# A change to a kernel

A Trainium2 kernel in raw Bass. Each change is traced through the code before it is run; then its result is given, and at the end why.

## The inputs

From the reference program:

~~~python
D_MODEL = 1024
BATCH = 1
SEQ = 512
DEPTH = 1
GLA_HEADS = 4
GLA_DK = 128
GLA_DV = 128
GLA_RANK = 16
GLA_TAU = 16.0
GLA_CHUNK = 64
CONV_CH = D_MODEL // 2
CONV_K = 3
SWA_Q_HEADS = 8
SWA_KV_HEADS = 2
SWA_HEAD_DIM = 64
SWA_WINDOW = 128
D_FF = 2816
FFN_CONV_K = 3
N_BRANCH = 3
EPS = 1e-6
MIX_SIZES = (
    GLA_HEADS * GLA_DK,
    GLA_HEADS * GLA_DK,
    GLA_HEADS * GLA_DV,
    GLA_HEADS * GLA_DV,
    GLA_RANK,
    CONV_CH,
    CONV_CH,
    CONV_CH,
    SWA_Q_HEADS * SWA_HEAD_DIM,
    SWA_KV_HEADS * SWA_HEAD_DIM,
    SWA_KV_HEADS * SWA_HEAD_DIM,
    N_BRANCH * D_MODEL,
)
D_IN_TOTAL = sum(MIX_SIZES)
DEPTH_2 = 2
ATTN_HEADS = 8
ATTN_HEAD_DIM = 64
ATTN_WIDTH = ATTN_HEADS * ATTN_HEAD_DIM
IDX_HEADS = 4
IDX_HEAD_DIM = 64
MAX_TOPK = 256
Q_BLOCK = 128
HGRN_HEADS = 4
HGRN_KEY_DIM = 128
HGRN_VAL_DIM = 128
HGRN_F_WIDTH = HGRN_HEADS * HGRN_KEY_DIM
HGRN_WIDTH = HGRN_HEADS * HGRN_VAL_DIM
HGRN_CHUNK = 64
D_FF_2 = -(-8 * D_MODEL // (3 * 256)) * 256
def setup_inputs(seed=0):
    out = dict(first_inputs(seed))
    for name, value in second_inputs(seed + 1).items():
        if name != "x":
            out[name + "_2"] = value
    return out
def setup_inputs(seed=0):
    import zlib
    import numpy as np
    out = dict(_drawn_inputs(seed))
    spreads = {}
    factors = {'gla_b_alpha': 8.0,
     'gla_norm_g': 7.172,
     'swa_sinks': 8.0,
     'g_ffn': 3.686,
     'norm_mix_2': 5.458,
     'norm_ffn_2': 4.767,
     'q_norm_2': 8.0,
     'k_norm_2': 8.0,
     'hgrn_norm_2': 8.0,
     'hgrn_lower_bound_2': 6.152}
    for name, (base, spread) in spreads.items():
        noise = np.random.default_rng([zlib.crc32(name.encode()), seed]).standard_normal(out[name].shape)
        drawn = base * np.exp(spread * noise) if base else spread * noise
        out[name] = __import__('jax').numpy.asarray(drawn.astype(out[name].dtype))
    for name, factor in factors.items():
        out[name] = (out[name] * factor).astype(out[name].dtype)
    return out
~~~

## The kernel

This version passes the check below. Parts that the changes do not touch are left out, as marked.

~~~python
from contextlib import ExitStack
import concourse.bass as bass
from concourse import mybir
import numpy as np
F32 = mybir.dt.float32
F32R = mybir.dt.float32r
I32 = mybir.dt.int32
U8 = mybir.dt.uint8
ALU = mybir.AluOpType
ACT = mybir.ActivationFunctionType
AX = mybir.AxisListType.X
P = 128
T = 512
NT = T // P
# ... lines 15 to 17 left out
H = 4
MIX = 512
# ... lines 20 to 29 left out
HD = 64
LAYERS = 2
TOPK = 128
LEVELS = 7
# ... lines 34 to 55 left out
K_ID, K_BLK, K_ROT, K_CAUS, K_DIST, K_INV = 0, 128, 256, 384, 512, 768
N_CONST = 769
N_SUM = LEVELS + 2
class Semaphores:
    def __init__(self, sem):
# ... lines 61 to 74 left out
        self.hi_done = sem("hi_done")
        self.lo_done = sem("lo_done")
        self.pair_full = sem("pair_full")
# ... lines 78 to 91 left out
        self.scale_done = sem("scale_done")
# ... lines 93 to 98 stand in the diff
        self.ln_done = sem("ln_done")
# ... lines 100 to 108 left out
        self.lev_ready = sem("lev_ready")
# ... lines 110 to 130 left out
        self.pv_read = sem("pv_read")
# ... lines 132 to 134 left out
        self.rope_done = sem("rope_done")
# ... lines 136 to 149 left out
        self.dve_chain = sem("dve_chain")
class Place:
    def __init__(self):
# ... lines 153 to 158 stand in the diff
        r0, nk = rows or (0, w.shape[0] // P)
        v = w[r0 * P:(r0 + nk) * P, :].rearrange("(k p) n -> p k n", p=P)
        width = 256 if nk > 4 or rows else 512
        out.append((v[:, :, c0:c0 + width], nk, width))
# ... lines 163 to 204 left out
CORE_UNITS = NT * H // 2
# ... lines 206 to 208 left out
SIDE_POST_1 = (4, 8)
# ... lines 210 to 216 stand in the diff
assert sum(SIDE_POST_2) + SIDE_SPARSE[0] + sum(SIDE_SPARSE[1]) == MERGE_STEPS
LEVEL_ENDS = (1, 3, 6)
SLOPES = [2.0 ** -(h + 1) for h in range(AH)]
LOW_PIECE = 512
BARE_MIX_1, BARE_CONV, BARE_MIX_2, BARE_FFN = 2, 4, 4, 2
SHADOW = {(2, False): (2, 6), (4, False): (2, 2, 2, 2), (4, True): (0, 1, 2, 2, 3)}
def core_steps(total, unit, slot):
    second = 2 if total >= 5 * CORE_UNITS else 1
    return (1, second, share(total - (3 + second) * CORE_UNITS, CORE_UNITS, unit), 1, 1)[slot]
def share(total, parts, i):
    return total * (i + 1) // parts - total * i // parts
def build_program(nc, a, out):
    panels = weight_panels(a)
    n_panels = len(panels)
    ctx = ExitStack()
    with ctx:
        def sb(name, shape, dt=F32):
# ... lines 234 to 239 left out
        raw = [sb(f"raw{i}", [P, 2048]) for i in range(3)]
        wh = [sb(f"wh{i}", [P, 2048], F32R) for i in range(3)]
        tmp = [sb(f"tmp{i}", [P, 2, T]) for i in range(4)]
        const = sb("const", [P, N_CONST])
# ... lines 244 to 251 left out
        small = sb("small", [P, 64])
        cosT = sb("cosT", [P, T])
        sinT = sb("sinT", [P, T])
# ... lines 255 to 258 left out
        ident, blk, rot = const[:, K_ID:K_ID + P], const[:, K_BLK:K_BLK + P], const[:, K_ROT:K_ROT + P]
        causal = const[:, K_CAUS:K_CAUS + P]
        dist = const[:, K_DIST:K_DIST + 2 * P]
        psum = ctx.enter_context(nc.psum_tensor("psum", [P, 8, T], F32))
        pair = [psum[:, 0:2, :], psum[:, 2:4, :]]
        X = [psum[:, 4 + b, :] for b in range(4)]
        X4 = psum[:, 4:8, :]
        arena = (nc.sbuf_base + 31) // 32 * 32
        def at(name, kib, shape, dt=F32):
            return nc.alloc_sbuf_tensor_at(name, shape, dt, offset=arena + int(kib * 1024))
        wl = [nc.alloc_sbuf_tensor_at(f"wl{i}", [P, 2048], F32R, offset=ring + 8192 * i) for i in range(3)]
# ... lines 270 to 290 left out
        sk = at("sk", 57, [P, 2, T])
# ... lines 292 to 294 left out
        av = at("av", 65, [P, NT, MIX])
        iq = at("iq", 73, [P, 2, T])
        ik = at("ik", 77, [P, T])
        qk_pair = [aq[:, 0:2, :], aq[:, 2:4, :], ak[:, 0:2, :], ak[:, 2:4, :]]
# ... lines 299 to 306 left out
        silu1 = at("silu1", 12, [P, 2, T])
        bias2 = at("bias2", 42, [P, 3 * P])
        bias3 = at("bias3", 20, [P, 4 * P])
# ... lines 310 to 316 stand in the diff
        early = [at(f"early{i}", 24 + 4 * i, [P, 2, T]) for i in range(2)]
# ... lines 318 to 331 left out
        mrow = at("mrow", 51, [P, (N_SUM + LEVELS + 3) * P])
        posi = at("posi", 61, [P, T], I32)
        assert arena + 79 * 1024 <= nc.sbuf_usable_end, (arena, nc.sbuf_usable_end)
        S = Semaphores(lambda name: ctx.enter_context(nc.semaphore(name)))
        x_in = [S.x_in0, S.x_in1]
        raw_in = [S.raw_in0, S.raw_in1, S.raw_in2]
# ... lines 338 to 343 stand in the diff
                self.at = {}
            def up(self, sem, by=1):
                self.at[sem.name] = self.at.get(sem.name, 0) + by
                return self.at[sem.name]
        def take_on(side, steps):
            for _ in range(steps):
                next(side)
# ... lines 351 to 363 left out
        def wview(t, p):
            nk, width = panels[p][1:3]
            return t[p % 3][:, 0:nk * width].rearrange("p (k n) -> p k n", k=nk)
        @block.tensor
        def _(pe):
            t = Turns()
            n = Place()
            mm = nc.tensor.matmul
            def panel():
                pe.wait_ge(S.lo_done, n.p + 1)
                n.p += 1
                return wview(wh, n.p - 1), wview(wl, n.p - 1)
            def new_pair():
                if n.q >= 2:
                    pe.wait_ge(pair_free[n.q % 2], n.q // 2)
                n.q += 1
# ... lines 380 to 389 stand in the diff
                    ins = mm(dst, x, y, start=first and i == 0, stop=last and i == len(todo) - 1)
                return ins
            def project(xh, xl, offsets=(0, P), w=None):
                h, l = w or panel()
                dst = new_pair()
                nk = h.shape[1]
                if n.fresh:
# ... lines 397 to 404 left out
                    ins.then_inc(S.pair_full, 1)
# ... lines 406 to 472 left out
            def core(side, total, logs=0):
# ... lines 474 to 482 left out
                values = n.q - 1
# ... lines 484 to 490 stand in the diff
                    if u == 0:
                        take_on(side, core_steps(total, u, 0))
# ... lines 493 to 517 left out
                    for i in range(2):
                        h = 2 * hp + i
                        ins = mm(X[1][:, i * P:(i + 1) * P], gk[:, h, tok], gq[:, h, tok], start=True, stop=True)
                    for l in range(LEVELS):
                        pe.wait_ge(S.lev_ready, t.up(S.lev_ready))
                        for i in range(2):
                            ins = mm(level_scores(l)[:, i, :, :], dec[:, i, l, :], odd_blocks(dec[:, i, l, :], l),
# ... lines 525 to 534 stand in the diff
                        pe.wait_ge(pair_free[values % 2], values // 2 + 1)
                    for i in range(2):
                        h = 2 * hp + i
                        ins = mm(X[0][:, i * P:(i + 1) * P], gv[:, m, h * P:(h + 1) * P], attT[:, i, :], start=True, stop=(m == 0))
# ... lines 539 to 549 left out
            def core_chunked(side, total):
# ... lines 551 to 554 left out
                    ins.then_inc(S.lg_T, 1)
# ... lines 556 to 562 stand in the diff
                        take_on(side, core_steps(total, u, 0))
# ... lines 564 to 582 left out
                    for c0, keys, queries in ((0, C_LEVEL, C_LEVEL), (2 * P, C_KEY, C_QUERY)):
                        pe.wait_ge(S.lev_ready, t.up(S.lev_ready))
                        for i in range(2):
# ... lines 586 to 593 stand in the diff
                    if u == 0:
                        pe.wait_ge(pair_free[values % 2], values // 2 + 1)
                    for i in range(2):
                        h = 2 * hp + i
                        ins = mm(X[0][:, i * P:(i + 1) * P], gv[:, m, h * P:(h + 1) * P], attT[:, i, :], start=True, stop=(m == 0))
# ... lines 599 to 628 left out
            def attention(q, kof, vof, blocks, side, first_steps, side_steps, indexed=False):
# ... lines 630 to 664 left out
                for i, (m, p) in enumerate(HEAD_PAIRS):
# ... lines 666 to 673 left out
                    if i + 2 < len(HEAD_PAIRS):
# ... lines 675 to 681 stand in the diff
                for j in range(2):
                    dst = new_pair()
                    for i in range(2):
                        half = slice(HD * i, HD * (i + 1))
                        ins = mm(dst[:, i, 0:(m + 1) * P], iq[half, j, m * P:(m + 1) * P], ik[half, 0:(m + 1) * P],
                                 start=True, stop=True)
                    ins.then_inc(S.pair_full, 1)
# ... lines 689 to 717 left out
            def side_core_1():
                for _ in range(9):
                    yield from project(uh, ul)
                dst = new_pair()
                pe.wait_ge(S.sv_copied, 1)
                for m in range(NT):
# ... lines 724 to 756 stand in the diff
                yield
# ... lines 758 to 795 left out
            attention(sq, lambda h: sk[HD * (h % 2):HD * (h % 2 + 1), h // 4, :],
# ... lines 797 to 802 stand in the diff
                opening(BARE_MIX_2, final=(l == 0))
                if l == 0:
# ... lines 805 to 811 stand in the diff
                side = merge(0)
                indexed_post(side, SIDE_POST_2)
                attention(aq, lambda h: ak[HD * (h % 2):HD * (h % 2 + 1), h // 2, :],
# ... lines 815 to 820 stand in the diff
            for i in range(2 * NT):
# ... lines 822 to 825 left out
                    ins = nc.tensor.transpose(X[i % 4][:, c * P:(c + 1) * P], xT[:, 4 * half + c, m * P:(m + 1) * P], ident)
# ... lines 827 to 837 stand in the diff
                        sp.dma_start(xtok[:, :, cols], a["x"][0].rearrange("(n p) d -> p n d", p=P)[:, :, cols]).then_inc(x_in[half], 16)
                if p == 2:
                    sp.dma_start(mrow[:], a["c_masks"]).then_inc(S.masks_in, 16)
                    sp.dma_start(posi[:], a["positions_2"].partition_broadcast(P)).then_inc(S.masks_in, 16)
            for n in range(NT):
# ... lines 843 to 859 stand in the diff
            n = Place()
            fn = nc.scalar.activation
            def ahead(end=n_panels, done=0):
                while n.hi < end and (n.hi < 3 or panel_end[n.hi - 3] < n.q + done):
                    p = n.hi
# ... lines 865 to 876 stand in the diff
                    dst = dst.rearrange("p (b x) c -> p b x c", b=2)
                act.wait_ge(S.pair_full, n.q)
                fn(dst, src, ACT.Copy, **kw).then_inc(pair_free[(n.q - 1) % 2], 1)
                ahead()
                yield
            def wait_steps(k):
                for _ in range(k):
                    yield
            def passed(steps):
                yield from wait_steps(steps - 1)
# ... lines 887 to 889 left out
            def full():
# ... lines 891 to 894 left out
                act.wait_ge(S.pair_full, n.q)
# ... lines 896 to 966 left out
            def core(scale, side, total):
                def copy_logs(u):
                    act.wait_ge(S.lg_T, t.up(S.lg_T))
                    fn(lth[:, u % 2, :, :], X[0][:, 0:2 * P].rearrange("p (h f) -> p h f", h=2), ACT.Copy,
# ... lines 971 to 976 stand in the diff
# ... lines 977 to 979 left out
                    if u + 1 < CORE_UNITS:
                        copy_logs(u + 1)
# ... lines 982 to 989 stand in the diff
                    act.wait_ge(S.lg_T, t.up(S.lg_T))
                    fn(lth[:, u % 2, :, :], X[0][:, 0:2 * P].rearrange("p (h f) -> p h f", h=2), ACT.Copy,
# ... lines 992 to 997 stand in the diff
                       scale=-1.0).then_inc(S.dec_done, 1)
                    if u + 1 < CORE_UNITS:
                        copy_logs(u + 1)
# ... lines 1001 to 1008 stand in the diff
# ... lines 1009 to 1011 left out
            def inverse_root(y):
# ... lines 1013 to 1023 stand in the diff
                act.wait_ge(S.g_prod, t.up(S.g_prod))
                nc.scalar.copy(brh[0][:, 2 * j:2 * j + 2, :], tmp[3][:]).then_inc(S.b_hi, 1)
            def core_post(side, side_steps):
                act.wait_ge(S.out_read, t.up(S.out_read, CORE_UNITS))
                for j in range(2):
# ... lines 1029 to 1035 left out
                    logarithm(tmp[2][:], tmp[1][:])
# ... lines 1037 to 1047 stand in the diff
                    mean_square(tmp[1][:], X4[:, 0:2, :], 1.0 / P, S.g_mean)
                    act.wait_ge(S.g_mean, t.up(S.g_mean))
                    logarithm(tmp[2][:], tmp[1][:])
# ... lines 1051 to 1062 stand in the diff
                inverse_root(tmp[2][:]).then_inc(S.g_root, 1)
# ... lines 1064 to 1169 left out
            def side_core_1():
# ... lines 1171 to 1176 left out
                for j in range(2):
                    yield from evict(sq[:, 2 * j:2 * j + 2, :], scale=HD ** -0.5)
# ... lines 1179 to 1184 stand in the diff
                src = next_pair()
                act.wait_ge(S.pair_full, n.q)
                fn(sv[:].rearrange("p m c -> p (m c)"), src[:, 0, :], ACT.Copy).then_inc(pair_free[(n.q - 1) % 2], 1)
                ahead()
                yield
            def side_core_2():
                def squared(j):
                    src = next_pair()
# ... lines 1193 to 1199 stand in the diff
                    act.wait_ge(S.pair_full, n.q)
                    if j > 0:
# ... lines 1202 to 1211 stand in the diff
                yield from passed(2)
# ... lines 1213 to 1232 stand in the diff
                yield
                yield from evict(av[:, :, 256:512], 256)
                yield from wait_steps(3)
                act.wait_ge(S.out_read, t.up(S.out_read, CORE_UNITS - 1))
# ... lines 1237 to 1255 left out
            for r, src in ((V_QN, a["q_norm_2"]), (V_KN, a["k_norm_2"])):
                for half in range(2):
                    loads.append((vrow[r:r + LAYERS, HD * half:HD * (half + 1)], src))
            assert len(loads) == N_LOADS
            for dst, src in loads:
# ... lines 1261 to 1270 stand in the diff
            finish(passed(1))
            finish(evict(gq[:, 0:2, :], scale=P ** -0.5))
            act.wait_ge(S.setup_done, 1)
            fn(sinT[:], tmp[3][:, 0, :], ACT.Sin)
            fn(cosT[:], tmp[3][:, 1, :], ACT.Sin)
            fn(small[:, 1:5], small[:, 11:15], ACT.Sigmoid)
            fn(small[:, 5:9], small[:, 15:19], ACT.Sigmoid).then_inc(S.trig_done, 1)
# ... lines 1278 to 1295 left out
            for l in range(LAYERS):
# ... lines 1297 to 1327 left out
                if l == 0:
                    act.wait_ge(S.scale_cols, 1)
                for j in range(2):
                    if l == 0:
                        src = next_pair()
                        act.wait_ge(S.pair_full, n.q)
# ... lines 1334 to 1345 left out
                n.merged = 0
# ... lines 1347 to 1352 stand in the diff
            n = Place()
            v = nc.vector
            def next_pair():
                n.q += 1
                return pair[(n.q - 1) % 2]
            def wait_steps(k):
                for _ in range(k):
                    yield
            def passed(steps):
                yield from wait_steps(steps - 1)
                next_pair()
                yield
            def low(dst, src, high, sem=S.dve_chain):
                v.tensor_tensor(dst, src, high.bitcast(F32), ALU.subtract).then_inc(sem, 1)
                dve.wait_ge(sem, t.up(sem))
            def gather(s, final=False, first=False):
                dve.wait_ge(S.n_square, t.up(S.n_square))
                for b in range(2 if final else 1):
                    a = tmp[(s + 2) % 4] if first else tmp[s % 2 + 2 * b]
                    signal = S.dve_chain if final and b == 0 else S.n_part
                    if s == 0:
                        v.tensor_tensor(sqsum[:, b, :], a[:, 0, :], a[:, 1, :], ALU.add).then_inc(signal, 1)
# ... lines 1375 to 1397 left out
            def roots(g, bare, final=False, turns=None):
                dve.wait_ge(S.n_root, t.up(S.n_root))
                first = scale1 if final else scale
# ... lines 1401 to 1571 left out
            def attention(blocks, sink, side, first_steps, side_steps, selection=None):
# ... lines 1573 to 1600 left out
                def back(i):
                    st = stat[:, 8 * (i % 2):8 * (i % 2) + 8]
                    dve.wait_ge(S.prob_done, t.up(S.prob_done))
                    if sink:
                        v.tensor_tensor(st[:, 4:6], st[:, 4:6], st[:, 6:8], ALU.add).then_inc(S.dve_chain, 1)
# ... lines 1606 to 1608 left out
                    v.tensor_copy(inverse[:].rearrange("p (e d) -> p e d", e=2),
                                  st[:, 0:2].unsqueeze(2).to_broadcast([P, 2, HD])).then_inc(S.inverted, 1)
                    dve.wait_ge(S.inverted, t.up(S.inverted))
                def out(i):
# ... lines 1613 to 1617 left out
                    v.tensor_tensor(o, o, X[3][:, P:2 * P], ALU.mult).then_inc(S.pv_read, 1)
# ... lines 1619 to 1630 stand in the diff
                    if i + 2 < len(HEAD_PAIRS):
# ... lines 1632 to 1639 left out
            def halve(s):
                dve.wait_ge(S.m_hi, t.up(S.m_hi))
                v.scalar_tensor_tensor(ul[:, 2 * s:2 * s + 2, :], merged[:, 2 * s:2 * s + 2, :], 0.5,
                                       uh[:, 2 * s:2 * s + 2, :].bitcast(F32), ALU.mult, ALU.subtract).then_inc(S.m_lo, 1)
# ... lines 1644 to 1729 left out
            def score_keys(m):
                sc = scores[m - 1]
                for j in range(2):
                    next_pair()
                    dve.wait_ge(pair_free[(n.q - 1) % 2], (n.q - 1) // 2 + 1)
                    for i in range(2):
                        r, wt = index_tiles(m)[j][:, i, :], iw[:, m, 2 * j + i:2 * j + i + 1]
                        signal = S.i_scored if m == 1 and i + j == 2 else S.dve_chain
                        if i + j == 0:
                            v.tensor_scalar(sc, r, wt, None, ALU.mult).then_inc(signal, 1)
                        else:
                            v.scalar_tensor_tensor(sc, r, wt, sc, ALU.mult, ALU.add).then_inc(signal, 1)
                        dve.wait_ge(signal, t.up(signal))
                own = sc[:, m * P:]
                v.tensor_tensor(own, own, causal, ALU.add).then_inc(S.dve_chain, 1)
                dve.wait_ge(S.dve_chain, t.up(S.dve_chain))
# ... lines 1746 to 1759 left out
            def side_core_1():
                w = lambda k, ch: vec[:, V_CONV + 4 * k + ch:V_CONV + 4 * k + ch + 1]
                for j in range(2):
# ... lines 1763 to 1770 left out
                    dve.wait_ge(S.pair_full, n.q)
# ... lines 1772 to 1781 left out
                    dve.wait_ge(S.pair_full, n.q)
# ... lines 1783 to 1790 left out
                yield from wait_steps(3)
# ... lines 1792 to 1817 stand in the diff
                    v.tensor_tensor(qk_pair[j], qk_pair[j], tmp[3][:], ALU.mult).then_inc(S.r_normed, 1)
# ... lines 1819 to 1821 left out
                dve.wait_ge(S.pair_full, n.q)
                v.tensor_copy(ik[0:HD, :], src[0:HD, 0, :])
                v.tensor_copy(ik[HD:P, :], src[0:HD, 0, :])
                v.tensor_copy(iwT, src[HD:HD + 4, 0, :]).then_inc(pair_free[(n.q - 1) % 2], 1)
                dve.wait_ge(pair_free[(n.q - 1) % 2], (n.q - 1) // 2 + 1)
                yield
                v.tensor_tensor(ikcos[:], ik[:], cosT[:], ALU.mult).then_inc(S.dve_chain, 1)
# ... lines 1829 to 1831 left out
                next_pair()
# ... lines 1833 to 1844 stand in the diff
                dve.wait_ge(pair_free[queries % 2], queries // 2 + 1)
                v.tensor_tensor(iq[:], iq[:], cosT[:].unsqueeze(1).to_broadcast([P, 2, T]), ALU.mult).then_inc(S.dve_chain, 1)
                dve.wait_ge(S.dve_chain, t.up(S.dve_chain))
                v.tensor_tensor(iq[:], iq[:], tmp[2][:], ALU.add).then_inc(S.rope_done, 1)
                dve.wait_ge(S.rope_done, t.up(S.rope_done))
                yield
                next_pair()
# ... lines 1852 to 1858 stand in the diff
                    yield
# ... lines 1860 to 1862 left out
                score_keys(1)
# ... lines 1864 to 1870 left out
                take_on(selection, SELECT_CORE[1])
# ... lines 1872 to 1881 stand in the diff
            dve.wait_ge(S.dve_chain, t.up(S.dve_chain))
# ... lines 1883 to 1898 left out
            v.tensor_tensor(small[:, 32:40], vec[:, V_GFIN:V_GFIN + DC], vec[:, V_NMIX:V_NMIX + DC], ALU.mult).then_inc(S.dve_chain, 1)
# ... lines 1900 to 1918 left out
            dve.wait_ge(S.pair_full, n.q)
# ... lines 1920 to 1926 left out
            v.tensor_copy(pairmask[:].rearrange("p l t -> p (l t)"),
                          mrow[:, N_SUM * P:(N_SUM + LEVELS + 1) * P]).then_inc(S.dve_chain, 1)
            dve.wait_ge(S.dve_chain, t.up(S.dve_chain))
            v.tensor_copy(chunkmask[:], mrow[:, (N_SUM + LEVELS + 1) * P:(N_SUM + LEVELS + 2) * P]).then_inc(S.dve_chain, 1)
# ... lines 1931 to 1935 left out
            v.tensor_tensor(small[:, 11:15], lb1, lb0, ALU.subtract).then_inc(S.dve_chain, 1)
            dve.wait_ge(S.dve_chain, t.up(S.dve_chain))
            v.tensor_tensor(small[:, 15:19], lb0, lb1, ALU.subtract).then_inc(S.dve_chain, 1)
            dve.wait_ge(S.dve_chain, t.up(S.dve_chain))
# ... lines 1940 to 1945 stand in the diff
            v.tensor_scalar(angle, tmp[2][:, 0, :], const[:, K_INV:K_INV + 1], None, ALU.mult).then_inc(S.dve_chain, 1)
            dve.wait_ge(S.dve_chain, t.up(S.dve_chain))
            v.tensor_scalar(turns, angle, 1.0 / (2 * np.pi), MAGIC, ALU.mult, ALU.add).then_inc(S.dve_chain, 1)
            dve.wait_ge(S.dve_chain, t.up(S.dve_chain))
            v.tensor_scalar(turns, turns, MAGIC, None, ALU.subtract).then_inc(S.dve_chain, 1)
            dve.wait_ge(S.dve_chain, t.up(S.dve_chain))
            for part in TWO_PI:
                v.scalar_tensor_tensor(angle, turns, -part, angle, ALU.mult, ALU.add).then_inc(S.dve_chain, 1)
# ... lines 1954 to 1958 left out
            v.scalar_tensor_tensor(turns, angle, float(np.pi / 2), turns, ALU.add, ALU.add).then_inc(S.dve_chain, 1)
# ... lines 1960 to 1985 left out
            for l in range(LAYERS):
                opened = roots(gain_first if l == 0 else gains(V_NMIX + DC * l), BARE_MIX_2, l == 0)
                for j in range(2):
# ... lines 1989 to 1993 left out
                    else:
                        full()
                        dve.wait_ge(pair_free[(n.q - 1) % 2], (n.q - 1) // 2 + 1)
                        for i in range(2):
# ... lines 1998 to 2000 left out
                            v.tensor_scalar(ta[:, i, :], ta[:, i, :], span, lo, ALU.mult, ALU.add).then_inc(signal, 1)
                            dve.wait_ge(signal, t.up(signal))
                        for i in range(2):
                            c = 2 * j + i
                            span = small[:, 5 + c:6 + c]
# ... lines 2006 to 2009 left out
# ... lines 2010 to 2022 stand in the diff
# ... lines 2023 to 2027 left out
                dve.wait_ge(S.pair_full, n.q)
                selection = select_all()
# ... lines 2030 to 2095 left out
~~~

## The check

Each version is built for the chip and then run in the instruction-level simulator with its race detector on. The run must end, and the outputs must be finite and agree with the reference within bounds. A version can fail by a data race, a semaphore race, a deadlock, NaN or inf, wrong values, a read of memory that it has not written, or a refusal by the build. The simulator fills memory that was never written with NaN and refuses most reads of bytes that still belong to an earlier tile.

## Change 1, to the kernel above

~~~diff
--- before.py
+++ after.py
@@ -93,6 +93,7 @@
         self.scale_T = sem("scale_T")
         self.scale_cols = sem("scale_cols")
         self.g_mean = sem("g_mean")
+        self.turned = sem("turned")
         self.alpha_done = sem("alpha_done")
         self.soft_done = sem("soft_done")
         self.decay_up = sem("decay_up")
@@ -153,6 +154,7 @@
         self.p = self.q = self.hi = self.merged = 0
         self.fresh = 0
         self.bare = 0
+        self.hold = None
 def weight_panels(a):
     out = []
     def cols(w, c0, rows=None):
@@ -210,7 +212,7 @@
 SIDE_POST_2 = (2, 4)
 SIDE_WINDOW = (1, [7, 9, 9, 10])
 SIDE_SPARSE = (2, [4] * NT)
-SELECT_CORE, SELECT_POST = (8, 8), 9
+SELECT_CORE, SELECT_POST = (8, 8), 5
 HEAD_PAIRS = [(m, p) for m in range(NT) for p in range(AH // 2)]
 SELECT_LATE = ((NT - 1) * TOPK // 8 - sum(SELECT_CORE) - SELECT_POST, (NT - 1) * AH // 2 - 1)
 assert sum(SIDE_POST_1) + SIDE_WINDOW[0] + sum(SIDE_WINDOW[1]) == 2 * MERGE_STEPS
@@ -310,7 +312,6 @@
         iwT = at("iwT", 65, [P, T])[HD:HD + 4, :]
         ikcos = at("ikcos", 67, [P, T])
         qksq = at("qksq", 69, [P, 2, T])
-        rot_gain = [const[:, K_DIST + i * P:K_DIST + (i + 1) * P] for i in range(2)]
         prob = [tmp[0], tmp[1]]
         probT = [tmp[2][:], at("probT1", 18, [P, 2, 2 * T])[:, :, 0:T]]
         merged = at("merged", 32, [P, DC, T])
@@ -338,6 +339,7 @@
         pair_free = [S.pair_free0, S.pair_free1]
         panel_end = [0] * n_panels
         low_after = {}
+        turn_after = {}
         block = ctx.enter_context(nc.Block())
         class Turns:
             def __init__(self):
@@ -380,10 +382,6 @@
                 return pair[(n.q - 1) % 2]
             def ended():
                 return sum(1 for end in panel_end if end)
-            def hold_lows(first, sem):
-                for p in range(first, ended()):
-                    if p + 3 < n_panels:
-                        low_after[p + 3] = (sem, t.at[sem.name])
             def products(dst, terms, first, last):
                 todo = [xy for h, l, r, q in terms for xy in ((h, r), (h, q), (l, r))]
                 for i, (x, y) in enumerate(todo):
@@ -484,7 +482,6 @@
                 if n.fresh:
                     pe.wait_ge(n.fresh, t.up(n.fresh, DC))
                     n.fresh = 0
-                free = ended() - 1
                 for u in range(CORE_UNITS):
                     m, hp = u // 2, u % 2
                     tok = slice(m * P, (m + 1) * P)
@@ -525,10 +522,8 @@
                                      start=True, stop=True)
                         if l in LEVEL_ENDS:
                             ins.then_inc(S.att_done, 1)
-                    hold_lows(free, S.lev_ready)
                     take_on(side, core_steps(total, u, 2))
                     take_on(side, core_steps(total, u, 3))
-                    free = ended()
                     pe.wait_ge(S.pairs_done, t.up(S.pairs_done))
                     pe.wait_ge(S.kdt_done, t.up(S.kdt_done))
                     if u == 0:
@@ -556,7 +551,6 @@
                 pe.wait_ge(S.lg_ready, t.up(S.lg_ready))
                 turn_logs(0)
                 values = n.q - 1
-                free = ended() - 1
                 for u in range(CORE_UNITS):
                     m, hp = u // 2, u % 2
                     if u == 0:
@@ -586,8 +580,6 @@
                             ins = mm(X[3][:, c0 + i * P:c0 + (i + 1) * P], cdec[:, i, keys, :], cdec[:, i, queries, :],
                                      start=True, stop=True)
                     ins.then_inc(S.att_done, 1)
-                    hold_lows(free, S.lev_ready)
-                    free = ended()
                     take_on(side, core_steps(total, u, 2) + core_steps(total, u, 3))
                     pe.wait_ge(S.pairs_done, t.up(S.pairs_done))
                     pe.wait_ge(S.kdt_done, t.up(S.kdt_done))
@@ -675,7 +667,6 @@
                         qk(i + 2)
                 pe.wait_ge(S.pt_read, t.up(S.pt_read))
                 pv(len(HEAD_PAIRS) - 1)
-                pe.wait_ge(S.pv_read, t.up(S.pv_read))
                 pe.wait_ge(S.logit_done, t.up(S.logit_done))
                 finish(side)
             def index(m):
@@ -724,33 +715,23 @@
                     ins = nc.tensor.transpose(dst[:, 0, m * P:(m + 1) * P], tmp[0][:, 0, m * P:(m + 1) * P], ident)
                 ins.then_inc(S.pair_full, 1)
                 yield
-            def turn(src, by):
-                dst = new_pair()
-                for i in range(src.shape[1]):
-                    ins = mm(dst[:, i, :], by, src[:, i, :], start=True, stop=True)
-                ins.then_inc(S.pair_full, 1)
             def side_core_2():
                 yield from project(uh, ul, (0,))
                 yield from project(uh, ul)
-                queries = n.q - 1
+                turn_after[n.p - 1] = (-1, n.q - 1)
                 dst = new_pair()
-                mm(dst[:, 0, :], rot, ik[:], start=True, stop=True)
                 for m in range(NT):
                     ins = nc.tensor.transpose(dst[:, 1, 4 * m:4 * m + 4], iwT[:, m * P:(m + 1) * P], ident[HD:HD + 4, HD:HD + 4])
                 ins.then_inc(S.pair_full, 1)
-                pe.wait_ge(pair_free[queries % 2], queries // 2 + 1)
-                turn(iq, rot)
                 yield
                 for j in range(4):
                     yield from project(uh, ul)
-                    mine = n.q - 1
+                    turn_after[n.p - 1] = (j, n.q - 1)
                     dst = new_pair()
                     pe.wait_ge(S.squared, t.up(S.squared))
                     for i in range(2):
                         ins = mm(dst[:, i, :], blk, qksq[:, i, :], start=True, stop=True)
                     ins.then_inc(S.pair_full, 1)
-                    pe.wait_ge(pair_free[mine % 2], mine // 2 + 1)
-                    turn(qk_pair[j], rot_gain[j // 2])
                     yield
                 yield from project_tokens()
                 index(1)
@@ -797,6 +778,7 @@
                       lambda h, b: sv[:, b, HD * (h // 4):HD * (h // 4 + 1)], lambda m: (max(m - 1, 0), m + 1),
                       side, *SIDE_WINDOW)
             finish(merge(2))
+            pe.wait_ge(S.pv_read, t.up(S.pv_read))
             output()
             ffn(BARE_CONV)
             for l in range(LAYERS):
@@ -805,7 +787,7 @@
                     pe.wait_ge(S.scale_done, 1)
                     for m in range(NT):
                         ins = nc.tensor.transpose(X[2][:, m * P:(m + 1) * P], scale[:, m * P:(m + 1) * P], ident)
-                    ins.then_inc(S.scale_T, 1)
+                    mm(X[3][:, 0:5], rot, small[:, 45:50], start=True, stop=True).then_inc(S.scale_T, 1)
                 for _ in range(2):
                     finish(project_tokens(xh=vh, xl=vl) if l == 0 else project_tokens())
                 core(side_core_2(), SIDE_CORE_2, 2 * l)
@@ -815,6 +797,7 @@
                           lambda h, b: av[:, b, HD * h:HD * (h + 1)], lambda m: (0, m + 1),
                           side, *SIDE_SPARSE, True)
                 finish(merge(2))
+                pe.wait_ge(S.pv_read, t.up(S.pv_read))
                 output()
                 ffn(BARE_FFN)
             pe.wait_ge(pair_free[(n.q - 1) % 2], (n.q - 1) // 2 + 1)
@@ -827,11 +810,28 @@
                 ins.then_inc(S.y_T, 1)
         @block.sync
         def _(sp):
+            t = Turns()
+            def turn_halves(dst, src):
+                for c in range(0, P, HD):
+                    sp.dma_start(dst[c:c + HD // 2], src[c + HD // 2:c + HD]).then_inc(S.turned, 16)
+                    sp.dma_start(dst[c + HD // 2:c + HD], src[c:c + HD // 2]).then_inc(S.turned, 16)
             sp.dma_start(const[:], a["c_const"]).then_inc(S.ident_in, 16)
             for p, (src, nk, width) in enumerate(panels):
                 if p >= 3:
                     sp.wait_ge(S.pair_full, panel_end[p - 3])
                 sp.dma_start(wview(raw, p), src).then_inc(raw_in[p % 3], 16)
+                if p - 3 in turn_after:
+                    j, q = turn_after[p - 3]
+                    sp.wait_ge(pair_free[q % 2], q // 2 + 1)
+                    if j < 0:
+                        sp.wait_ge(pair_free[(q - 1) % 2], (q - 1) // 2 + 1)
+                        turn_halves(tmp[1][:, 0, :], ik[:])
+                        turn_halves(tmp[2][:], iq[:])
+                    else:
+                        sp.wait_ge(S.rope_done, t.up(S.rope_done))
+                        if j == 3:
+                            t.up(S.rope_done)
+                        turn_halves(tmp[2][:], qk_pair[j])
                 if p == 0:
                     for half in range(2):
                         cols = slice(D // 2 * half, D // 2 * (half + 1))
@@ -843,17 +843,6 @@
                 sp.wait_ge(S.y_out, 2 * n + 2)
                 sp.dma_start(out[0, n * P:(n + 1) * P, :], xtok[:, n, :]).then_inc(S.out_stored, 16)
             sp.wait_ge(S.out_stored, 16 * NT)
-        @block.gpsimd
-        def _(pool):
-            for p in range(n_panels):
-                nk, width = panels[p][1:3]
-                pool.wait_ge(S.hi_done, p + 1)
-                if p in low_after:
-                    pool.wait_ge(*low_after[p])
-                for c0 in range(0, nk * width, LOW_PIECE):
-                    w = slice(c0, c0 + LOW_PIECE)
-                    ins = nc.gpsimd.tensor_tensor(wl[p % 3][:, w], raw[p % 3][:, w], wh[p % 3][:, w].bitcast(F32), ALU.subtract)
-                ins.then_inc(S.lo_done, 1)
         @block.scalar
         def _(act):
             t = Turns()
@@ -865,12 +854,18 @@
                     nk, width = panels[p][1:3]
                     act.wait_ge(raw_in[p % 3], 16 * (p // 3 + 1))
                     nc.scalar.copy(wh[p % 3][:, 0:nk * width], raw[p % 3][:, 0:nk * width]).then_inc(S.hi_done, 1)
+                    if n.hold:
+                        low_after[p] = (S.lev_ready, n.hold)
                     n.hi += 1
             def next_pair():
                 n.q += 1
                 return pair[(n.q - 1) % 2]
-            def evict(dst, tokens=None, **kw):
-                yield from wait_steps(3)
+            def cast_late():
+                yield
+                ahead()
+                yield from wait_steps(2)
+            def evict(dst, tokens=None, steps=None, **kw):
+                yield from steps or wait_steps(3)
                 src = next_pair()
                 if tokens:
                     src = src.rearrange("p b (x c) -> p b x c", x=2)[:, :, :, 0:tokens]
@@ -971,6 +966,7 @@
                        scale=scale).then_inc(S.lt_hi, 1)
                 copy_logs(0)
                 for u in range(CORE_UNITS):
+                    n.hold = t.up(S.lev_ready, LEVELS)
                     for i in range(2):
                         if i > 0:
                             take_on(side, core_steps(total, u, 0))
@@ -982,8 +978,11 @@
                     take_on(side, core_steps(total, u, 1))
                     act.wait_ge(S.kd_T, t.up(S.kd_T))
                     nc.scalar.copy(kdt[:], X[0][:, 0:2 * P].rearrange("p (h f) -> p h f", h=2)).then_inc(S.kdt_done, 1)
-                    for slot in (2, 3, 4):
-                        take_on(side, core_steps(total, u, slot))
+                    n.hold = None
+                    take_on(side, core_steps(total, u, 2) + core_steps(total, u, 3))
+                    if u + 1 < CORE_UNITS:
+                        n.hold = t.at["lev_ready"] + LEVELS
+                    take_on(side, core_steps(total, u, 4))
                 finish(side)
             def core_chunked(scale, side, total):
                 def copy_logs(u):
@@ -992,6 +991,7 @@
                        scale=scale).then_inc(S.lt_hi, 1)
                 copy_logs(0)
                 for u in range(CORE_UNITS):
+                    n.hold = t.up(S.lev_ready, 2)
                     act.wait_ge(S.sums_done, t.up(S.sums_done))
                     fn(cdec[:, :, 0:4, :].rearrange("p h l t -> p h (l t)"), X4[:, 1:3, :], ACT.Exp)
                     fn(cdec[:, :, C_KEY, :], X4[:, 1:3, C_QUERY * P:(C_QUERY + 1) * P], ACT.Exp,
@@ -1001,8 +1001,11 @@
                     take_on(side, core_steps(total, u, 0) + core_steps(total, u, 1))
                     act.wait_ge(S.kd_T, t.up(S.kd_T))
                     nc.scalar.copy(kdt[:], X[0][:, 0:2 * P].rearrange("p (h f) -> p h f", h=2)).then_inc(S.kdt_done, 1)
-                    for slot in (2, 3, 4):
-                        take_on(side, core_steps(total, u, slot))
+                    n.hold = None
+                    take_on(side, core_steps(total, u, 2) + core_steps(total, u, 3))
+                    if u + 1 < CORE_UNITS:
+                        n.hold = t.at["lev_ready"] + 2
+                    take_on(side, core_steps(total, u, 4))
                 finish(side)
             def mean_square(x, src, scale, signal):
                 fn(x, src, ACT.Identity, bias=small[:, 0:1], scale=scale).then_inc(signal, 1)
@@ -1013,11 +1016,12 @@
                 fn(y, y, ACT.Exp, scale=-0.5).then_inc(S.act_chain, 1)
                 act.wait_ge(S.act_chain, t.up(S.act_chain))
                 return fn(tmp[3][:], y, ACT.Square)
-            def silu_gate(dst):
+            def silu_gate(dst, cast=True):
                 src = next_pair()
                 act.wait_ge(S.pair_full, n.q)
                 fn(dst, src, ACT.Silu).then_inc(pair_free[(n.q - 1) % 2], 1)
-                ahead()
+                if cast:
+                    ahead()
             def square_heads(j):
                 fn(tmp[1][:], gq[:, 2 * j:2 * j + 2, :], ACT.Square).then_inc(S.g_square, 1)
             def high_branch(j):
@@ -1037,11 +1041,12 @@
                     inverse_root(tmp[2][:]).then_inc(S.g_root, 1)
                     high_branch(j)
                     take_on(side, side_steps[j])
-            def rectify(m, j):
+            def rectify(m, j, cast=True):
                 src = next_pair()
                 act.wait_ge(S.pair_full, n.q)
                 fn(index_tiles(m)[j], src[:, :, 0:(m + 1) * P], ACT.Relu).then_inc(pair_free[(n.q - 1) % 2], 1)
-                ahead()
+                if cast:
+                    ahead()
             def indexed_post(side, side_steps):
                 def root_heads():
                     act.wait_ge(S.g_summed, t.up(S.g_summed))
@@ -1051,12 +1056,13 @@
                 root_heads()
                 act.wait_ge(S.i_scored, t.up(S.i_scored))
                 inverse_root(tmp[2][:]).then_inc(S.g_root, 1)
-                silu_gate(silu1[:])
-                rectify(2, 0)
+                silu_gate(silu1[:], cast=False)
+                rectify(2, 0, cast=False)
                 high_branch(0)
-                rectify(2, 1)
+                rectify(2, 1, cast=False)
                 act.wait_ge(S.out_read, t.up(S.out_read))
                 square_heads(1)
+                ahead()
                 take_on(side, side_steps[0])
                 root_heads()
                 act.wait_ge(S.g_split, t.up(S.g_split))
@@ -1179,6 +1185,8 @@
                 yield from wait_steps(3)
                 src = next_pair()
                 act.wait_ge(S.pair_full, n.q)
+                fn(sk[HD:P, 0, :], src[0:HD, 0, :], ACT.Copy)
+                fn(sk[0:HD, 1, :], src[HD:P, 0, :], ACT.Copy)
                 fn(tmp[0][:, 0, :], src[:, 1, :], ACT.Copy).then_inc(S.sv_copied, 1)
                 ahead()
                 yield
@@ -1193,7 +1201,6 @@
                     act.wait_ge(S.pair_full, n.q)
                     fn(qksq[:], src, ACT.Square).then_inc(S.squared, 1)
                     fn(qk_pair[j], src, ACT.Copy).then_inc(pair_free[(n.q - 1) % 2], 1)
-                    ahead()
                 def rooted(j):
                     src = next_pair()
                     mean = n.q - 1
@@ -1202,10 +1209,8 @@
                         act.wait_ge(S.r_normed, t.up(S.r_normed))
                     else:
                         act.wait_ge(S.rope_done, t.up(S.rope_done))
+                        t.up(S.rope_done, 4)
                     mean_square(tmp[1][:], src, 1.0 / HD, pair_free[mean % 2])
-                    ahead()
-                    next_pair()
-                    ahead()
                     act.wait_ge(pair_free[mean % 2], mean // 2 + 1)
                     logarithm(tmp[0][:], tmp[1][:])
                     inverse_root(tmp[0][:]).then_inc(S.r_root, 1)
@@ -1213,20 +1218,16 @@
                 yield from evict(iq[:])
                 src = next_pair()
                 act.wait_ge(S.pair_full, n.q)
-                fn(tmp[1][:, 0, :], src[:, 0, :], ACT.Copy)
                 fn(iw[:].rearrange("p m h -> p (m h)"), src[:, 1, 0:4 * NT], ACT.Copy,
                    scale=1.0 / 16).then_inc(pair_free[(n.q - 1) % 2], 1)
-                ahead()
-                next_pair()
-                ahead()
                 yield
                 for j in range(4):
-                    yield from wait_steps(3)
+                    yield from cast_late()
                     squared(j)
                     yield
                     rooted(j)
                     yield
-                yield from evict(av[:, :, 0:256], 256)
+                yield from evict(av[:, :, 0:256], 256, cast_late())
                 act.wait_ge(S.r_normed, t.up(S.r_normed))
                 rectify(1, 0)
                 rectify(1, 1)
@@ -1261,10 +1262,11 @@
                 nc.scalar.dma_start(dst, src).then_inc(S.consts_in, 16)
             first_squares(V_GMIX)
             opened = roots(BARE_MIX_1, turns=(2, 3, 3))
+            ahead(4, done=2)
             next(opened)
             finish(passed(1))
             next(opened)
-            ahead(4, done=1)
+            ahead(5, done=2)
             next(opened)
             finish(passed(1))
             n.bare = 0
@@ -1347,6 +1349,17 @@
                 finish(merge(late, last=True))
                 squares(gains(V_NFFN + DC * l))
                 ffn(False, roots(BARE_FFN), gains(V_NMIX + DC * (l + 1)) if l + 1 < LAYERS else None)
+        @block.gpsimd
+        def _(pool):
+            for p in range(n_panels):
+                nk, width = panels[p][1:3]
+                pool.wait_ge(S.hi_done, p + 1)
+                if p in low_after:
+                    pool.wait_ge(*low_after[p])
+                for c0 in range(0, nk * width, LOW_PIECE):
+                    w = slice(c0, c0 + LOW_PIECE)
+                    ins = nc.gpsimd.tensor_tensor(wl[p % 3][:, w], raw[p % 3][:, w], wh[p % 3][:, w].bitcast(F32), ALU.subtract)
+                ins.then_inc(S.lo_done, 1)
         @block.vector
         def _(dve):
             t = Turns()
@@ -1619,12 +1632,12 @@
                 front(0)
                 take_on(side, first_steps)
                 front(1)
-                if selection:
-                    score_keys(NT - 1)
                 for i, (m, p) in enumerate(HEAD_PAIRS):
                     if i > 0:
                         out(i - 1)
                     back(i)
+                    if selection and i == 0:
+                        score_keys(NT - 1)
                     if selection and i < SELECT_LATE[1]:
                         take_on(selection, share(*SELECT_LATE, i))
                     take_on(side, share(side_steps[m], AH // 2, p))
@@ -1792,26 +1805,23 @@
                 src = next_pair()
                 dve.wait_ge(S.pair_full, n.q)
                 v.tensor_copy(sk[0:HD, 0, :], src[0:HD, 0, :])
-                v.tensor_copy(sk[HD:P, 0, :], src[0:HD, 0, :])
-                v.tensor_copy(sk[0:HD, 1, :], src[HD:P, 0, :])
                 dve.wait_ge(S.sv_copied, 1)
                 v.tensor_copy(sk[HD:P, 1, :], src[HD:P, 0, :]).then_inc(pair_free[(n.q - 1) % 2], 1)
                 yield
                 yield from passed(1)
             def side_core_2(l, selection):
-                def sine(dst):
-                    src = next_pair()
-                    dve.wait_ge(S.pair_full, n.q)
-                    v.tensor_tensor(dst, src, sinT[:].unsqueeze(1).to_broadcast([P, 2, T]),
-                                    ALU.mult).then_inc(pair_free[(n.q - 1) % 2], 1)
-                    dve.wait_ge(pair_free[(n.q - 1) % 2], (n.q - 1) // 2 + 1)
+                def sine(c, copies):
+                    dve.wait_ge(S.turned, t.up(S.turned, 16 * copies))
+                    v.scalar_tensor_tensor(tmp[2][:], tmp[2][:], small[:, c:c + 1], sinT[:].unsqueeze(1).to_broadcast([P, 2, T]),
+                                           ALU.mult, ALU.mult).then_inc(S.dve_chain, 1)
+                    dve.wait_ge(S.dve_chain, t.up(S.dve_chain))
                 def cosines(j):
                     x = qk_pair[j]
                     v.scalar_tensor_tensor(x, x, gains_of(l)[j // 2], cosT[:].unsqueeze(1).to_broadcast([P, 2, T]),
                                            ALU.mult, ALU.mult).then_inc(S.dve_chain, 1)
                     dve.wait_ge(S.dve_chain, t.up(S.dve_chain))
-                    v.tensor_tensor(x, x, tmp[2][:], ALU.add).then_inc(S.dve_chain, 1)
-                    dve.wait_ge(S.dve_chain, t.up(S.dve_chain))
+                    v.tensor_tensor(x, x, tmp[2][:], ALU.add).then_inc(S.rope_done, 1)
+                    dve.wait_ge(S.rope_done, t.up(S.rope_done))
                 def normed(j):
                     dve.wait_ge(S.r_root, t.up(S.r_root))
                     newton(tmp[1][:], tmp[0][:])
@@ -1833,12 +1843,12 @@
                 queries = n.q - 1
                 yield
                 next_pair()
-                turned = n.q - 1
-                sine(tmp[2][:])
+                weights = n.q - 1
+                sine(54, 8)
                 yield
                 yield from wait_steps(2)
-                dve.wait_ge(pair_free[turned % 2], turned // 2 + 1)
-                v.tensor_tensor(ik[:], tmp[1][:, 0, :], sinT[:], ALU.mult).then_inc(S.dve_chain, 1)
+                dve.wait_ge(pair_free[weights % 2], weights // 2 + 1)
+                v.scalar_tensor_tensor(ik[:], tmp[1][:, 0, :], small[:, 54:55], sinT[:], ALU.mult, ALU.mult).then_inc(S.dve_chain, 1)
                 dve.wait_ge(S.dve_chain, t.up(S.dve_chain))
                 v.tensor_tensor(ik[:], ik[:], ikcos[:], ALU.add).then_inc(S.dve_chain, 1)
                 dve.wait_ge(S.dve_chain, t.up(S.dve_chain))
@@ -1852,7 +1862,7 @@
                 yield
                 for j in range(4):
                     next_pair()
-                    sine(tmp[2][:])
+                    sine(50 + 2 * l + j // 2, 4)
                     yield
                     yield from wait_steps(2)
                     cosines(j)
@@ -1872,10 +1882,6 @@
                 yield
             def gains_of(l):
                 return small[:, 9 + l:10 + l], vech[:, V_KN + l:V_KN + l + 1]
-            def turns_with_gains(l):
-                for by, g in zip(rot_gain, gains_of(l)):
-                    v.tensor_scalar(by, rot, g, None, ALU.mult).then_inc(S.dve_chain, 1)
-                    dve.wait_ge(S.dve_chain, t.up(S.dve_chain))
             v.memset(ones[:], 1.0).then_inc(S.dve_chain, 1)
             dve.wait_ge(S.dve_chain, t.up(S.dve_chain))
             v.memset(small[:, 0:1], EPS).then_inc(S.dve_chain, 1)
@@ -1940,6 +1946,12 @@
             for l in range(LAYERS):
                 v.tensor_scalar(small[:, 9 + l:10 + l], vech[:, V_QN + l:V_QN + l + 1], -HD ** -0.5, None, ALU.mult).then_inc(S.dve_chain, 1)
                 dve.wait_ge(S.dve_chain, t.up(S.dve_chain))
+            for l in range(LAYERS):
+                for i, g in enumerate(gains_of(l)):
+                    v.tensor_copy(small[:, 45 + 2 * l + i:46 + 2 * l + i], g).then_inc(S.dve_chain, 1)
+                    dve.wait_ge(S.dve_chain, t.up(S.dve_chain))
+            v.memset(small[:, 49:50], 1.0).then_inc(S.dve_chain, 1)
+            dve.wait_ge(S.dve_chain, t.up(S.dve_chain))
             angle, turns = tmp[3][:, 0, :], tmp[3][:, 1, :]
             v.tensor_copy(tmp[2][:, 0, :], posi[:]).then_inc(S.dve_chain, 1)
             dve.wait_ge(S.dve_chain, t.up(S.dve_chain))
@@ -2010,13 +2022,15 @@
                     full()
                 if l == 0:
                     dve.wait_ge(S.scale_T, 1)
-                    v.tensor_copy(small[:, 40:44], X[2].rearrange("p (m t) -> p m t", m=NT)[:, :, 0]).then_inc(S.scale_cols, 1)
+                    v.tensor_copy(small[:, 40:44], X[2].rearrange("p (m t) -> p m t", m=NT)[:, :, 0]).then_inc(S.dve_chain, 1)
+                    dve.wait_ge(S.dve_chain, t.up(S.dve_chain))
+                    v.tensor_copy(small[:, 50:55], X[3][:, 0:5]).then_inc(S.scale_cols, 1)
+                    dve.wait_ge(S.scale_cols, 1)
                     next(opened)
                 for j in range(2 if l == 0 else 0):
                     dve.wait_ge(S.soft_done, t.up(S.soft_done))
                     v.tensor_tensor(lg[:, 2 * j:2 * j + 2, :], tmp[2 * j + 1][:], tmp[2 * j][:], ALU.subtract).then_inc(S.dve_chain, 1)
                     dve.wait_ge(S.dve_chain, t.up(S.dve_chain))
-                turns_with_gains(l)
                 v.memset(small[:, 31:32], 0.0).then_inc(S.lg_ready, 1)
                 dve.wait_ge(S.lg_ready, t.up(S.lg_ready))
                 for _ in range(2):
~~~

### Trace

1. Hunks in order.
- A semaphore `turned` and a field `n.hold` are added, and `SELECT_POST` goes from 9 to 5.
- `rot_gain` goes, and a dict `turn_after` comes.
- `hold_lows` and its `free` counters leave PE. `low_after`'s `lev_ready` holds are now filled from `ahead()` on ACT, and the Pool block moves below the ACT block.
- PE's `pv_read` wait moves from the end of `attention` to after `finish(merge(2))`.
- PE's `turn` matmuls go. SP gets `turn_halves` DMAs into `tmp[1]` and `tmp[2]`.
- `mm(X[3][:, 0:5], rot, small[:, 45:50]...)` is added before `scale_T`.
- ACT: `cast_late`, `cast=False`, holds by slot, fewer `next_pair`, `ahead(4, done=2)` and `ahead(5, done=2)`.
- ACT takes two of the `sk` copies from DVE.
- DVE: `sine(c, copies)`, `cosines` raises `rope_done`, `score_keys(NT - 1)` moves after `back(0)`, and small columns 45 to 54 are written.

2. Selection budget. The total is 3*16 = 48 rounds. The core takes 16 and post takes 5, so 27 are late, spread over (NT-1)*AH//2 - 1 = 11 parts. Block 2 needs 11 of them before the front of head pair 8, called at i = 6: 27*7//11 = 17, enough. Block 3 needs all 27 by i = 10: 27*11//11 = 27. `score_keys(3)` runs at i = 0, ahead of that block's rounds. `back` takes no pair, so pair numbers stay. The bytes behind `index_tiles(3)` are left out, so whether the later read meets another writer cannot be settled here.

3. Trace order of blocks. `turn_after` and `panel_end` are filled by the PE block, before SP reads them. `low_after` is filled by PE and ACT and read by Pool, now placed after both. Every dict is full when it is used.

4. Pair counts in `side_core_2`. PE takes ik, iq and weights, then (project, blk) four times: 3 + 8. ACT drops one `next_pair` after the weights and one in each `rooted`. DVE's `sine` no longer calls `next_pair`, once for the weights and once per j. The three engines shed five pairs each.

5. `rope_done` counts. DVE raises it once for iq and once in each of four `cosines`, so 5 per layer. ACT waits 1 and then does `t.up(S.rope_done, 4)`, giving 5; layer 1 waits 6. SP waits 1, 2, 3, 4 for j = 0..3 and adds one at j = 3, so 5; layer 1 starts at 6. These agree.

6. `turned` counts. One `turn_halves` issues 4 DMAs, 64 increments. The first `sine` has `copies` 8, so it waits 128, both transfers in full. Each j adds 64. Could a later transfer fill an earlier count? Turn j = 0 is issued after `rope_done` 1, which DVE raises after the 128 wait. Turn j = 1 waits for `rope_done` 2, raised by `cosines(0)` after the 192 wait. No two groups are in flight across a wait, so the shared-semaphore hazard of the Trainium skill's DMA page does not arise.

7. Are `tmp[2]` and `tmp[1]` overwritten too soon? Turn j writes `tmp[2]` after `cosines(j-1)` has read it. `tmp[1]` is filled after `pair_free` of both pairs, and ACT next writes it in `rooted(0)` behind `rope_done`, raised after ik's sine. The in-place changes of iq, ik and `qk_pair[j]` follow `turned`, so the DMA reads are over. `v.tensor_tensor(x, x, tmp[2][:], ALU.add).then_inc(S.rope_done, 1)` settles the reuse.

8. Rotation arithmetic. The old product gave the sum over k of rot[k,m] g[k] x[k]. With one nonzero per column in halves of 32, this is (rot^T g)[m] times the swapped x. `small[:, 50:54]` hold the four gain columns, indexed by 50 + 2*l + j//2, and column 54 holds the sign from ones. Columns 45 to 49 are written before the PE product; [128,5] fp32 out of K = 128 is legal. X[3] is read by DVE before `lg_ready`, which PE awaits before its core. Any other users of columns 45 to 54 would be in lines left out.

9. Can SP's new waits starve ACT's casts? Let K be project j = 0's panel. Load K+4 sits behind turn 0 only, and turn 0 needs `squared(0)` and `rope_done` 1. ACT casts K+4 in `cast_late` of j = 2, after `rooted(1)`. Both conditions are earlier on ACT and DVE, so no cycle.

10. Holds. The low part of a panel that ACT casts in slot 4 of unit u waits on Pool for the levels of u+1. Slots 4, 0 and 1 give at most 1 + 1 + 2 steps. An ordinary cast comes at the end of project p-2, so PE needs panel p on the fifth step after, in slot 2 or later, when the levels are done. In the last unit `n.hold` is None from slot 2 on. The count leaves PE room. The early `ahead(4, done=2)` needs only panel 0's pair, which PE computes among its bare pairs.

11. `pv_read`. `merge(2)` goes through pairs, banks 0 to 3, while the last PV result is in the X banks. PE waits before `output()`. Merge's own waits are left out.

12. The `sk` copies. ACT, after `pair_full`: `fn(sk[HD:P, 0, :], src[0:HD, 0, :], ACT.Copy)` and `fn(sk[0:HD, 1, :], src[HD:P, 0, :], ACT.Copy)`. DVE, after the same `pair_full`: `v.tensor_copy(sk[0:HD, 0, :], src[0:HD, 0, :])`, and only then `dve.wait_ge(S.sv_copied, 1)`. Are the writes apart? The four destinations are disjoint, and PE's read of sk is covered, since `sv_copied` comes from the last of ACT's three in-order ops. Are the reads apart? Before, ACT read `src[:, 1, :]`, the pair's second bank, while DVE read the first. Now both read `src[0:HD, 0, :]`, one bank and the same two quadrants, released by the same event. `sv_copied` orders only DVE's second copy. No wait stands between DVE's first copy and ACT's first two. Each read is 512 columns long, so overlap is likely. The Trainium skill's PSUM page says that ScalarE and VectorE reading the same bank and quadrant together raise a collision, reads against reads included, and may return wrong data.

13. Weighing. Counts, reuse of `tmp`, casts and holds close. What remains is the unordered pair of reads in step 12, met in the first core and present on every schedule. As plain data two reads do not conflict, so much depends on whether the check treats two reads of one bank as a conflict; the places left out in steps 2 and 8 are smaller risks. The forecast is a PSUM bank conflict between ACT and DVE on the first bank of the key/value pair.

Verdict before the run: it fails with a data race (chance of passing: 45 in 100).

### Result

The version failed with a data race.

~~~text
PsumBankConflict: PSUM bank conflict (core 0): Activation READ(psum) and the earlier DVE READ(psum) both use PSUM bank 2, partitions 0-31, and nothing orders them: the earlier instruction is DVE instruction #202 and engine Activation is only synchronized with DVE instructions through #198.
Prior Instruction I-16703 : DVE TensorCopy wait:S[pair_full]>=16 out=[dt.float32@sk_73_set:[[1024, 64], [1, 512]]] in=[dt.float32@psum_set+1024:[[4096, 64], [1, 512]]] 
Current Instruction I-13601 : ACT Activation wait:S[pair_full]>=16 out=[dt.float32@sk_73_set+65536:[[1024, 64], [1, 512]]] in=[dt.float32@psum_set+1024:[[4096, 64], [1, 512]], 0, 1, 0] func=ActivationFunctionType.Copy 
~~~

## Trying a fix

Step 12 found this fault: DVE's TensorCopy I-16703 and ACT's Activation I-13601, both after pair_full 16, read bank 2, partitions 0-31. `sv_copied` orders only DVE's second copy. The repair must put that wait before both DVE reads; no other printed place shares the slip.

~~~diff
--- before.py
+++ after.py
@@ -1805,6 +1805,6 @@
                 src = next_pair()
                 dve.wait_ge(S.pair_full, n.q)
+                dve.wait_ge(S.sv_copied, 1)
                 v.tensor_copy(sk[0:HD, 0, :], src[0:HD, 0, :])
-                dve.wait_ge(S.sv_copied, 1)
                 v.tensor_copy(sk[HD:P, 1, :], src[HD:P, 0, :]).then_inc(pair_free[(n.q - 1) % 2], 1)
                 yield
~~~

`sv_copied` rides on the last of ACT's three ops on this pair, so all its reads precede both DVE copies. ACT needs only `pair_full` there, so the earlier wait adds no cycle, and no count or pair changes. The run stopped in the first core, so the later turns, holds, column 50 to 54 writes and moved `pv_read` wait are still unproved. That hidden part is the main risk. Chance of passing: 72 in 100.

The patched version passed the check.

The run bears out that moving `dve.wait_ge(S.sv_copied, 1)` up cures the bank conflict; the patched version was not run on a chip. It keeps ACT's two copies and gives up DVE's first copy running beside ACT's reads. "The repair must put that wait before both DVE reads" is too strong: another order between the engines' reads would also serve. The other hunks passed together; none was tested alone.

## Why change 1 failed

Two engines may not use one PSUM bank and quadrant with nothing to order them, reads against reads included; the rule is in the Trainium skill's PSUM page and the check enforces it. Before the change ACT read only `src[:, 1, :]`, the pair's second bank, and DVE only the first, so these reads needed no wait between them. A chip would be exposed too: the page measured a collision error and mostly wrong data when such reads overlap. This kernel on a chip: not run.

The trace in hindsight. The forecast was right, and step 12 decided it. ACT's second copy reads `src[HD:P, 0, :]`, other quadrants than DVE's first copy, so of ACT's two new copies only the first meets that one. The counts of 27 late rounds, five shed pairs, 128 increments and `rope_done` 5 hold on recounting. Step 9's "sits behind turn 0 only" is too narrow: the turn of ik and iq also stands before load K+4 in SP's order, behind conditions that come earlier still, so the step's conclusion stays. The result settles step 13's doubt: two reads of one bank do count. The patched version keeps the rest of the change, and the check raised nothing on what steps 2, 8, 9, 10 and 11 weighed. Step 8's "one nonzero per column", step 10's step counts and step 11's merge waits rested on left-out lines.

To carry over. When part of a PSUM evacuation moves from one engine to another, list each engine's accesses by bank and quadrant and find an order between every cross-engine pair that shares both, reads against reads included; a shared `pair_full` orders neither against the other.
